# A change to a kernel

A Trainium2 kernel in raw Bass. Each change is traced through the code before it is run; then its result is given, and at the end why.

## The inputs

From the reference program:

~~~python
D_MODEL = 1024
BATCH = 1
SEQ = 256
DEPTH = 2
CHUNK = 64
QBLK = 128
A_HEADS = 4
A_DQK = 64
A_DV = 2 * A_DQK
B_HEADS = 4
B_DH = 128
C_HEADS = 4
C_DK = 128
C_DV = 256
ROPE_BASE = 10000.0
N_BRANCH = 3
D_FF = 2816
CONV_W = 3
LN_EPS = 1e-5
ALPHA = (2 * DEPTH) ** 0.25
BETA = (8 * DEPTH) ** -0.25
SPLITS = (A_HEADS * 2 * A_DQK, A_HEADS * 2 * A_DQK, A_HEADS * A_DV,
          B_HEADS * B_DH, B_HEADS * B_DH, B_HEADS * B_DH, B_HEADS,
          C_HEADS * C_DK, C_HEADS * C_DK, C_HEADS * C_DV, C_HEADS * C_DV,
          N_BRANCH * D_MODEL)
D_IN = int(sum(SPLITS))
SPLIT_IDX = tuple(int(v) for v in np.cumsum(SPLITS)[:-1])
N_MIXERS = 2
N_EVEN = (DEPTH + 1) // 2
N_ODD = DEPTH // 2
ALPHA_2 = (2.0 * DEPTH) ** 0.25
BETA_INIT = (8.0 * DEPTH) ** -0.25
GDN_K_HEADS = 4
GDN_V_HEADS = 8
GDN_HEAD_K = 128
GDN_HEAD_V = 128
GDN_KDIM = GDN_K_HEADS * GDN_HEAD_K
GDN_VDIM = GDN_V_HEADS * GDN_HEAD_V
GDN_CONV = 4
GDN_CHUNK = 64
GDN_QKV = 2 * GDN_KDIM + GDN_VDIM
def setup_inputs(seed=0):
    out = dict(first_inputs(seed))
    for name, value in second_inputs(seed + 1).items():
        if name != "x":
            out[name + "_2"] = value
    return out
def setup_inputs(seed=0):
    import zlib
    import numpy as np
    out = dict(_drawn_inputs(seed))
    spreads = {}
    factors = {'b_in': 4.112,
     'lam_q1': 43.81,
     'lam_k1': 5.207,
     'lam_q2': 8.0,
     'lam_k2': 5.32,
     'g_diff': 8.0,
     'g_ret': 8.0,
     'b_conv': 8.0,
     'a_norm_w_2': 18.332,
     'b_b_in_2': 5.057,
     'b_sinks_2': 8.0,
     'rel_bias_2': 3.052}
    for name, (base, spread) in spreads.items():
        noise = np.random.default_rng([zlib.crc32(name.encode()), seed]).standard_normal(out[name].shape)
        drawn = base * np.exp(spread * noise) if base else spread * noise
        out[name] = __import__('jax').numpy.asarray(drawn.astype(out[name].dtype))
    for name, factor in factors.items():
        out[name] = (out[name] * factor).astype(out[name].dtype)
    return out
~~~

## The kernel

This version passes the check below. Parts that the changes do not touch are left out, as marked.

~~~python
from contextlib import ExitStack
import math
import numpy as np
import concourse.bass as bass
from concourse import mybir
ALU = mybir.AluOpType
ACT = mybir.ActivationFunctionType
F32 = mybir.dt.float32
F32R = mybir.dt.float32r
AX = mybir.AxisListType.X
P = 128
S = 256
NT = S // P
D = 1024
KD = D // P
DEPTH = 2
# ... lines 17 to 27 left out
WQ_HEADS, WKV_HEADS, WD = 16, 2, 64
# ... lines 29 to 31 left out
NE = 8
FFE = 3584
NEG = -1.0e30
LAYERS = tuple(f"layer{l}" for l in range(DEPTH))
# ... lines 36 to 39 left out
def _halves(kind, n, halves=2):
# ... lines 41 to 43 left out
FRONT_SUMS = (2, 1, 3)
# ... lines 45 to 47 left out
        kind, c = ("A", n) if n < 3 else ("B", n - 3)
# ... lines 49 to 58 left out
NEXT = (2, 3, 0, 1)
W_LOADS = {
# ... lines 61 to 69 left out
ADA_LOADS = {part: [w for w in loads if w[0] == "next" or w[0] == "ada" and w[1] > 3] for part, loads in W_LOADS.items()}
# ... lines 71 to 75 left out
    rows = [("A", 0), ("adac", 0), ("lam", 0), ("ada", 4), ("A", 1), ("ada", 5), ("A", 2)]
    rows = rows if l else [("adac", 0)] + [r for r in rows if r[0] != "adac"]
# ... lines 78 to 90 left out
HALF = 2048
W_WIDTH = {"bf": 32, "ba": 128, "router": 64}
W_SLOTS, R_SLOTS, BANKS = 4, 4, 8
E_SLOTS, E_OVER, E_HIGHS = 9, 7, 6
# ... lines 95 to 183 left out
    half = C_DK // 2
# ... lines 185 to 206 left out
class Pass:
    def __init__(self, part, turn=None):
        self.part, self.turn = part, turn
    def value(self, per, k):
        for part, times in PASSES:
            if part == self.part:
                break
            assert times is not None or not per.get(part, 0)
            k += (times or 0) * per.get(part, 0)
        step = per.get(self.part, 0)
        return k if self.turn is None or step == 0 else self.turn * step + k
class Signal:
    def __init__(self, sem, name):
        self.sem, self.name, self.per, self.seen = sem, name, GIVEN.get(name, {}), {}
    def event(self, at):
        self.seen[at.part] = self.seen.get(at.part, 0) + 1
        return self.sem, 1
    def nth(self, at, k):
        return self.sem, at.value(self.per, k)
    def last(self, at):
        return self.nth(at, self.seen[at.part])
class Ring:
    def __init__(self, n, filled, freed, unit, order, count, start=None):
        self.n, self.filled, self.freed, self.unit = n, filled, freed, unit
        self.order, self.count, self.start = order, count, start or {}
# ... lines 232 to 235 left out
        slot = (i + self.start.get(at.part, 0)) % self.n
        return slot, i // self.n, self.users(slot)
    def slot(self, at, name):
        return self.place(at, name)[0]
    def vacant(self, at, name):
        slot, before, per = self.place(at, name)
        return self.freed[slot], at.value(per, before + 1)
    def fills(self, at, name):
        return self.filled[self.slot(at, name)], self.unit
    def full(self, at, name):
        slot, before, per = self.place(at, name)
        v = at.value(per, before + 1)
        return self.filled[slot], v * self.unit
    def part(self, at, name, k):
        sem, v = self.full(at, name)
        return sem, v - (self.unit - k) if k < self.unit else v
    def frees(self, at, name):
        return self.freed[self.slot(at, name)], 1
    def vacated(self, at, name):
        slot, before, per = self.place(at, name)
        return self.freed[slot], at.value(per, before + 2)
class Banks(Ring):
    def vacant(self, at, name):
        self.order[at.part].append(name)
        return super().vacant(at, name)
class Stream:
    def __init__(self, filled, freed, raised, lowered):
        self.filled, self.freed, self.raised, self.lowered = filled, freed, raised, lowered
    def slot(self, e, j):
        return (e * E_LOADS + j) % E_SLOTS if isinstance(e, int) else j % E_OVER
# ... lines 266 to 273 left out
    def vacant(self, e, j):
        return self.freed[self.slot(e, j)], self.turn(e, j, 1)
    def frees(self, e, j):
        return self.freed[self.slot(e, j)], 1
    def vacated(self, e, j):
        return self.freed[self.slot(e, j)], self.turn(e, j, 2)
    def fills(self, e, j):
        return self.filled[self.slot(e, j)], 16
    def full(self, e, j):
        return self.filled[self.slot(e, j)], self.turn(e, j, 1) * 16
# ... lines 284 to 287 left out
class Steps:
    def __init__(self):
        self.n, self.at = 0, None
    def count(self):
        self.n += 1
        return self.n
    def enter(self, part, turn=None):
        self.at, self.n = Pass(part, turn), 0
def program(nc, ins, out):
    ctx = ExitStack()
    with ctx:
        def sb(name, shape):
            return ctx.enter_context(nc.sbuf_tensor(name, shape, F32))
        def sem(name):
            return ctx.enter_context(nc.semaphore(name))
# ... lines 303 to 336 left out
        work = sb("work", [P, 1024])
# ... lines 338 to 344 left out
        spread = nc.dram_tensor("spread", (WQ_HEADS, P, 384), F32, kind="Internal").ap()
# ... lines 346 to 367 left out
        ada_acc = mod[:, 0:2, :]
# ... lines 369 to 381 left out
        ada_slots = view(18448, 2, HALF)
# ... lines 383 to 407 left out
        relrow = view(5632, 384)
        wbias = view(11776, WQ_HEADS, S)
# ... lines 410 to 445 left out
        csil = small[:, 226:234]
# ... lines 447 to 451 left out
        weights = Ring(W_SLOTS, [sem(f"weights_in{i}") for i in range(W_SLOTS)],
                       [sem(f"weights_freed{i}") for i in range(W_SLOTS)], 16, RING_LOADS,
                       {p: len(n) for p, n in RING_LOADS.items()}, RING_START)
        stream = Stream([sem(f"expert_in{i}") for i in range(E_SLOTS)],
                        [sem(f"expert_freed{i}") for i in range(E_SLOTS)],
                        sem("expert_raised"), sem("expert_lowered"))
# ... lines 458 to 485 left out
        def high_vacant(at, w):
            i = SPLIT[at.part].index(w)
            if i >= 2:
                return weights.vacated(at, SPLIT[at.part][i - 2])
            before = PASSES[[p for p, _ in PASSES].index(at.part) - 1][0]
            return weights.vacated(Pass(before), SPLIT[before][i - 2]) if SPLIT[before] else (weights.freed[i], 1)
        def raw(at, w):
            return W[:, weights.slot(at, w), :]
        def lows(at, w):
            return W_low[:, weights.slot(at, w), :]
        adas = Ring(2, [sem(f"ada_in{i}") for i in range(2)], [sem(f"ada_used{i}") for i in range(2)], 16,
                    ADA_LOADS, {p: len(n) for p, n in ADA_LOADS.items()})
        main_highs = Ring(2, [sem(f"high_ready{i}") for i in range(2)],
                          [sem(f"high_used{i}") for i in range(2)], 2, SPLIT,
                          {p: len(n) for p, n in SPLIT.items()})
        rows = Ring(R_SLOTS, [sem(f"rows_in{i}") for i in range(R_SLOTS)],
                    [sem(f"rows_freed{i}") for i in range(R_SLOTS)], 16, R_LOADS,
                    {p: len(n) for p, n in R_LOADS.items()})
        psum = Banks(BANKS, [sem(f"product_done{i}") for i in range(BANKS)],
                    [sem(f"bank_freed{i}") for i in range(BANKS)], 1, {p: [] for p, _ in PASSES}, JOBS)
# ... lines 506 to 511 stand in the diff
        ada_ready = sig("ada_ready")
        mod_ready = sig("mod_ready")
        c_silu = sig("c_silu")
        h_ready = sig("h_ready")
# ... lines 516 to 541 left out
        bias_made = sig("bias_made")
# ... lines 543 to 545 left out
        block = ctx.enter_context(nc.Block())
        @block.sync
        def _(sp):
            def load_weight(at, name, src):
                sp.wait_ge(*weights.vacant(at, name))
                n = W_WIDTH.get(name[0], HALF)
                sp.dma_start(raw(at, name)[:, 0:n], src[:, 0:n]).then_inc(*weights.fills(at, name))
# ... lines 553 to 583 left out
            def first_inputs():
                sp.dma_start(x[:, :, :], ins["x"].rearrange("(t p) d -> p t d", p=P)).then_inc(x_in, 16)
            def more_constants():
                sp.wait_ge(consts_in, 16)
                sp.dma_start(consts[:, 2 * P:], ins["constants"][:, 2 * P:]).then_inc(consts_in, 16)
            sp.dma_start(csil, ins["c_columns"]).then_inc(c_in, 16)
            sp.dma_start(consts[:, 0:2 * P], ins["constants"][:, 0:2 * P]).then_inc(consts_in, 16)
            for l in range(DEPTH):
                at = Pass(LAYERS[l])
                after = {("out", 0, 1): [("conv", 0)],
# ... lines 594 to 606 left out
            after = {("ba", 0, 0): [("lnc", 0), ("gconv", 0), ("gpar", 0)],
# ... lines 608 to 615 left out
            def load_expert(turn, j, e):
                sp.wait_ge(*stream.vacant(turn, j))
                sp.dma_start(expert_raw(turn, j), src[e, j]).then_inc(*stream.fills(turn, j))
            sp.wait_ge(*group_split.nth(at, 20))
            for e in range(NE):
                for j in range(E_LOADS):
                    if e == 0 and 3 <= j < 7:
                        sp.wait_ge(weights.freed[j - 3], Pass(EXPERTS[0]).value(weights.users(j - 3), 1))
# ... lines 624 to 627 left out
            sp.wait_ge(*plan_ready.nth(Pass(EXPERTS[0]), 1))
            n_over = sp.value_load(plan[0:1, 0:1], min_val=0, max_val=OVER)
            with sp.If(n_over):
                with sp.Fori(0, n_over) as i:
                    e = sp.value_load(plan[0:1, bass.ds(1 + i, 1)], min_val=0, max_val=NE - 1)
                    for j in range(E_LOADS):
                        load_expert(i, j, e)
            sp.wait_ge(stream.freed[8], stream.uses(8) + 1)
            at = Pass("end")
            for name in R_LOADS["end"]:
                load_row(at, name, row_source(at, name))
            for n in range(2):
                half = slice(n * 512, (n + 1) * 512)
# ... lines 641 to 667 stand in the diff
            at = None
            used = []
            def hand_back():
                while used:
                    w, job = used.pop()
                    pe.wait_ge(*psum.full(at, job))
                    pe.nop().then_inc(*weights.frees(at, w))
# ... lines 675 to 680 left out
            def chunk(name, w, src, kt, width, after=None, by_token=False):
                halves = (kt * width + HALF - 1) // HALF
                each = kt // halves
                for half in range(halves):
                    quarter = 2 * SPLIT[at.part].index(w + (half,)) + 1
# ... lines 686 to 688 left out
                    if half == 0:
                        acc = []
# ... lines 691 to 693 left out
                    for t in range(NT):
                        for k in range(each):
                            kk = half * each + k
                            if after is not None and k % 4 == 0:
                                group = t * 2 + kk // 4 if by_token else kk // 4 * NT + t
                                pe.wait_ge(*group_split.nth(at, after + group + 1))
# ... lines 700 to 709 left out
                    else:
                        last.then_inc(*weights.frees(at, w + (half,)))
# ... lines 712 to 716 left out
            def narrow(name, src, n, after=None):
                w, job = name + (0,), name + ("rows",)
                pe.wait_ge(*low_ready.nth(at, 2 * SPLIT[at.part].index(w) + 2))
# ... lines 720 to 722 left out
                for k in range(KD):
                    if after is not None and k % 4 == 0:
                        pe.wait_ge(*group_split.nth(at, after + 3 + k // 4))
# ... lines 726 to 738 left out
            def transposes(name, src, tiles, signal, first, waits_each=1, halves_each=0, by=None, quarters=None):
                hand_back()
                for q in quarters or range((tiles + 3) // 4):
                    for t in range(NT):
                        if signal is not None:
                            pe.wait_ge(*signal.nth(by or at, first + t * waits_each + q * halves_each))
# ... lines 745 to 786 left out
            def down(hid, tiles, between=lambda c: None):
                hand_back()
                jobs = [("down", t, n) for t in range(NT) for n in range(2)]
                acc = []
# ... lines 791 to 793 left out
                def row(k, j):
                    _, t, n = jobs[j]
# ... lines 796 to 819 left out
            def ada_first(c):
                pe.wait_ge(*psum.vacant(at, ("ada", c)))
                bank = banks[psum.slot(at, ("ada", c))]
                for half in range(2):
                    w = ("ada", c, half)
                    pe.wait_ge(*weights.full(at, w))
# ... lines 826 to 832 left out
                    if half == 0:
                        last.then_inc(*weights.frees(at, w))
# ... lines 835 to 837 left out
            def front_column(c):
                pe.wait_ge(*ada_ready.nth(at, FRONT_SUMS.index(c) + 1))
# ... lines 840 to 844 left out
            def ada_column(c):
                pe.wait_ge(*ada_ready.nth(at, c + 1 - ada_from))
                pe.wait_ge(*psum.vacant(at, ("ada", c)))
                bank = banks[psum.slot(at, ("ada", c))]
                for i in range(4):
                    a_ = c % 2 * 512 + i * P
                    last = mm(bank[:, i:i + 1], work[:, a_:a_ + P], ones[:, 0:1], start=True, stop=True)
                last.then_inc(*psum.fills(at, ("ada", c)))
            def ada_row(c):
                pe.wait_ge(*ada_ready.nth(at, c + 1 - ada_from))
# ... lines 855 to 858 left out
            def next_column(m):
                pe.wait_ge(*ada_ready.nth(at, 12 - ada_from + m + 1))
# ... lines 861 to 880 left out
            def attend_T(kind, h_, t, u, maps, src=None):
                hand_back()
                pe.wait_ge(*(probs if kind == "A" else exped).nth(at, u + 1))
# ... lines 884 to 902 left out
            pe.wait_ge(*c_silu.nth(Pass("start"), 1))
            for l in range(DEPTH):
                at = Pass(LAYERS[l])
                ada_from = 4 if l else 4 - len(FRONT_SUMS)
                if l:
                    norm_transposes("hT", 1, by=Pass(LAYERS[l - 1]))
                else:
# ... lines 910 to 912 left out
                    transposes("hT", x, KD, None, 0)
                    for c in FRONT_SUMS:
                        front_column(c)
# ... lines 916 to 924 stand in the diff
                narrow(("bf", 0), hTs, 4)
                def background():
                    for c in range(6):
                        yield from chunk(("C", c), ("C", c), hTs, KD, 512)
                    for c in range(6):
                        yield from chunk(("gate", c), ("gate", c), hTs, KD, 512)
                bg = background()
# ... lines 932 to 938 stand in the diff
                def scores_a(u):
                    h_, t = divmod(u, NT)
                    attend("A", h_, t, aT[:, h_, :], aT[:, 4 + h_, :], 2)
# ... lines 942 to 944 left out
                scores_a(0)
                for h_ in range(A_HEADS):
                    for t in range(NT):
# ... lines 948 to 956 stand in the diff
                            attend_out("A", ph, pt, u - 1, lambda m, kt: zA[:, kt, 1024 + ph * P:1024 + (ph + 1) * P], 1)
                        u += 1
                next(bg)
# ... lines 960 to 962 left out
                attend_out("A", 3, 1, u - 1, lambda m, kt: zA[:, kt, 1024 + 3 * P:1024 + 4 * P], 1)
# ... lines 964 to 1003 left out
                for _ in bg:
# ... lines 1005 to 1013 left out
                transposes("mT", mix, KD, h_ready, 1, 1, NT, quarters=(0,))
                run(c)
                transposes("mT", mix, KD, h_ready, 1, 1, NT, quarters=(1,))
                for n in range(2):
                    run(chunk(("out", n), ("out", n), mixTs, KD, 512, None if n else 12))
                norm_transposes("h2T", 0)
                def between_up(j):
                    if j == 12:
                        ada_row(10)
# ... lines 1023 to 1029 stand in the diff
            at = Pass("middle")
            norm_transposes("gxT", 1, by=Pass(LAYERS[-1]))
            narrow(("ba", 0), hTs, 16, 0)
            def qkv(i):
                quarter = 2 * SPLIT["middle"].index(("qkv", i, 0)) + 1
# ... lines 1035 to 1351 left out
            def expert(e, gather_next):
                done = []
                def hand_back_slot():
                    while done:
                        j, job = done.pop()
                        pe.wait_ge(*psum.full(at, job))
                        pe.nop().then_inc(*stream.frees(e, j))
# ... lines 1359 to 1366 left out
                for c in range(n):
                    pe.wait_ge(*psum.vacant(at, ("up", c)))
                    bank = banks[psum.slot(at, ("up", c))]
                    for half in range(2):
                        j = 2 * c + half
                        pe.wait_ge(*stream.is_lowered(e, j))
# ... lines 1373 to 1379 left out
                        if half == 0:
                            last.then_inc(*stream.frees(e, j))
# ... lines 1382 to 1395 left out
                acc = []
# ... lines 1397 to 1399 left out
                for k in range(FFE // P):
                    c, i = divmod(k, 2)
                    j = 2 * n + c
                    if i == 0:
                        pe.wait_ge(*stream.is_lowered(e, j))
# ... lines 1405 to 1415 left out
                    if i == 1 and k < FFE // P - 1:
                        last.then_inc(*stream.frees(e, j))
# ... lines 1418 to 1435 left out
            for e in range(NE - 1):
                at = Pass(EXPERTS[e])
                expert(e, True)
                chosen()
            at = Pass(EXPERTS[-1])
            expert(NE - 1, False)
            pe.wait_ge(*plan_ready.nth(Pass(EXPERTS[0]), 1))
            n_over = pe.value_load(plan[0:1, 0:1], min_val=0, max_val=OVER)
            with pe.If(n_over):
                with pe.Fori(0, n_over) as i:
                    at = Pass("over", i)
# ... lines 1447 to 1452 stand in the diff
            do = nc.scalar.activation
            def evacuate(jobs, dst, signal, scale=None):
                for job in jobs:
# ... lines 1456 to 1467 left out
            def raise_weight(at, w):
                if (at.part, w) not in EARLY:
                    act.wait_ge(*high_vacant(at, w))
                act.wait_ge(*weights.full(at, w))
                width = W_WIDTH.get(w[0], HALF)
                for cols in (slice(0, width // 2), slice(width // 2, width)):
                    do(high_slot(at, w)[:, cols], raw(at, w)[:, cols],
                       ACT.Copy).then_inc(main_highs.filled[main_highs.slot(at, w)], 1)
# ... lines 1476 to 1912 left out
            act.wait_ge(*plan_ready.nth(Pass(EXPERTS[0]), 1))
# ... lines 1914 to 1923 left out
        def _(dve):
            v = Steps()
            V = nc.vector
            tt, ts, stt = V.tensor_tensor, V.tensor_scalar, V.scalar_tensor_tensor
            def add_row(job, r, dst, width=512, plus=None):
                dve.wait_ge(*psum.full(v.at, job))
                bank = banks[psum.slot(v.at, job)]
                if plus is None:
                    tt(dst, bank[:, 0:width], r[:, 0:width], ALU.add).then_inc(*psum.frees(v.at, job))
                    dve.wait_ge(*psum.vacated(v.at, job))
                else:
                    stt(dst, bank[:, 0:width], plus, r[:, 0:width], ALU.add, ALU.add).then_inc(*psum.frees(v.at, job))
                    dve.wait_ge(*psum.vacated(v.at, job))
            def lower_weight(at, w):
                width = W_WIDTH.get(w[0], HALF)
                for n, cols in enumerate((slice(0, width // 2), slice(width // 2, width))):
                    dve.wait_ge(*main_highs.part(at, w, n + 1))
                    tt(lows(at, w)[:, cols], raw(at, w)[:, cols], high_slot(at, w)[:, cols].bitcast(F32),
                       ALU.subtract).then_inc(*low_ready.event(at))
            def low(n):
                for _ in range(n):
                    lower_weight(v.at, next(state["split"]))
# ... lines 1946 to 1948 left out
            def shifted(name, scale, shift, between=lambda q: None):
                for q in range(2):
# ... lines 1951 to 1957 left out
                    for t in range(NT):
# ... lines 1959 to 1961 left out
                        tt(hT_low[:, f, cols], hT[:, f, cols], hT_high[:, f, cols].bitcast(F32), ALU.subtract
                           ).then_inc(*group_split.event(v.at))
                    between(q)
            def lower_slot(e, j):
                dve.wait_ge(*stream.is_raised(e, j))
                tt(expert_low(e, j), expert_raw(e, j), expert_high(j).bitcast(F32), ALU.subtract
                   ).then_inc(stream.lowered, 1)
            def low_tiles(name, n, dst, first=0):
                for q in range(first, n):
                    for t in range(NT):
# ... lines 1972 to 1981 left out
                        dve.nop().then_inc(*group_split.event(v.at))
            def front_sum(c):
                acc = front_acc[c]
                for f in range(KD):
                    w = ("ada", c, f // 4)
                    if f % 4 == 0:
                        dve.wait_ge(*weights.full(v.at, w))
                    part = raw(v.at, w)[:, f % 4 * 512:(f % 4 + 1) * 512]
                    if f == 0:
                        i = ts(acc, part, csil[:, 0:1], None, ALU.mult)
                    else:
                        i = stt(acc, part, csil[:, f:f + 1], acc, ALU.mult, ALU.add)
                    i.then_inc(dve_done, 1)
                    dve.wait_ge(dve_done, v.count())
# ... lines 1996 to 2044 stand in the diff
                bank = banks[psum.slot(v.at, ("next", m))]
                d = modc[:, 4 * c:4 * c + 4]
                stt(d, bank[:, 0:4], 1.0 if c in (2, 3) else 0.0, d, ALU.add, ALU.add
                    ).then_inc(*psum.frees(v.at, ("next", m)))
                dve.wait_ge(*psum.vacated(v.at, ("next", m)))
            def fold(g, b, sh, sc, to):
# ... lines 2051 to 2054 left out
                tt(modc[:, to + 8:to + 16], modc[:, to + 8:to + 16], modc[:, sh:sh + 8], ALU.add).then_inc(dve_done, 1)
                dve.wait_ge(dve_done, v.count())
            def ada_in(c):
                if c in (4, 5, 10, 11):
                    dve.wait_ge(*rows.full(v.at, ("ada", c)))
                    r = R[:, rows.slot(v.at, ("ada", c)), :]
                    add_row(("ada", c), r, mod[:, (4, 5, 10, 11).index(c), :])
                    dve.nop().then_inc(*rows.frees(v.at, ("ada", c)))
                    return
                dve.wait_ge(*psum.full(v.at, ("ada", c)))
                bank = banks[psum.slot(v.at, ("ada", c))]
                n = (c if c < 4 else c - 2) * 4
                m = modc[:, n:n + 4]
                if c == 0:
                    tt(m, bank[:, 4:8], m, ALU.add).then_inc(dve_done, 1)
                    dve.wait_ge(dve_done, v.count())
                stt(m, bank[:, 0:4], 1.0 if c in (2, 3, 8, 9) else 0.0, m, ALU.add, ALU.add
                    ).then_inc(*psum.frees(v.at, ("ada", c)))
                dve.wait_ge(*psum.vacated(v.at, ("ada", c)))
# ... lines 2074 to 2088 left out
            def stat(t):
                V.bn_aggr(meanvar[:, t, :], stats[:, 2 * t:2 * t + 2, :]).then_inc(dve_done, 1)
                dve.wait_ge(dve_done, v.count())
                ts(inv[:, t:t + 1], meanvar[:, t, 1:2], EPS, None, ALU.add).then_inc(*var_ready.event(v.at))
# ... lines 2093 to 2110 left out
            def scale_x(at, name, n, signal=None):
# ... lines 2112 to 2116 left out
                tt(half, half, g.unsqueeze(1).to_broadcast([P, NT, 512]), ALU.mult).then_inc(*rows.frees(at, (name, f"g{n}")))
                dve.wait_ge(*rows.vacated(at, (name, f"g{n}")))
                tt(half, half, b.unsqueeze(1).to_broadcast([P, NT, 512]), ALU.add).then_inc(*rows.frees(at, (name, f"b{n}")))
# ... lines 2120 to 2122 left out
            def residual(jobs, gate, alpha, last=True):
                for job in jobs:
# ... lines 2125 to 2128 left out
                    if gate is None:
                        stt(dst, dst, alpha, bank[:, :], ALU.mult, ALU.add).then_inc(*psum.frees(v.at, job))
                        dve.wait_ge(*psum.vacated(v.at, job))
                    else:
                        tt(work[:, 0:512], bank[:, :], mod[:, gate + n, :], ALU.mult).then_inc(*psum.frees(v.at, job))
                        dve.wait_ge(*psum.vacated(v.at, job))
                        stt(dst, dst, alpha, work[:, 0:512], ALU.mult, ALU.add).then_inc(dve_done, 1)
# ... lines 2136 to 2186 left out
            def hidden_conv(n, hid, taps, between):
# ... lines 2188 to 2199 left out
                for j in range(n):
# ... lines 2201 to 2204 left out
                    stt(c[:, 1:S], u[:, 0:S - 1], taps[:, n + j:n + j + 1], c[:, 1:S], ALU.mult, ALU.add).then_inc(dve_done, 1)
                    dve.wait_ge(dve_done, v.count())
                    stt(c[:, 2:S], u[:, 0:S - 2], taps[:, j:j + 1], c[:, 2:S], ALU.mult, ALU.add).then_inc(*hid_pre.event(v.at))
# ... lines 2208 to 2216 left out
            def mask(kind, h_, t, u, maps, scale, bias):
                K = (t + 1) * P
                b = u % 2
                for m in range(maps):
# ... lines 2221 to 2223 left out
                    stt(scores[:, b, m, 0:K], bank[:, 0:K], scale, bias(m, K), ALU.mult, ALU.add).then_inc(*psum.frees(v.at, job))
# ... lines 2225 to 2233 left out
            for l in range(DEPTH):
# ... lines 2235 to 2273 left out
                def take_chunk(kind, c, dst, signal):
                    dve.wait_ge(*rows.full(v.at, (kind, c)))
                    r = R[:, rows.slot(v.at, (kind, c)), :]
                    for t in range(NT):
                        add_row((kind, c, t), r, dst(t))
# ... lines 2279 to 2298 stand in the diff
                                      ).then_inc(*rows.frees(v.at, ("adac", 0)))
                        dve.wait_ge(*rows.vacated(v.at, ("adac", 0)))
# ... lines 2301 to 2307 stand in the diff
                tt(logf[:, 0:8].rearrange("p (t h) -> p t h", t=NT),
                   banks[psum.slot(v.at, ("bf", 0))][:, 0:8].rearrange("p (t h) -> p t h", t=NT),
                   r[:, 0:4].unsqueeze(1).to_broadcast([P, NT, 4]), ALU.add).then_inc(*psum.frees(v.at, ("bf", 0)))
# ... lines 2311 to 2317 stand in the diff
                        r = R[:, rows.slot(v.at, (kind, c)), :]
                        for t in range(NT):
                            add_row((kind, c, t), r, dst(t))
                        dve.nop().then_inc(*rows.frees(v.at, (kind, c)))
# ... lines 2322 to 2325 left out
                    for c in range(6):
                        part = (zCqk, zCv, zCg)[c // 2]
                        one("C", c, lambda t: part[:, t, (c % 2) * 512:(c % 2 + 1) * 512])
                        yield
                    for c in range(6):
                        g = (gA, gB, gC)[c // 2]
                        one("gate", c, lambda t: g[:, t, (c % 2) * 512:(c % 2 + 1) * 512])
                        yield
# ... lines 2334 to 2350 left out
                def log_forget():
                    stt(t8, f8, -1.0, f8, ALU.mult, ALU.min).then_inc(dve_done, 1)
# ... lines 2353 to 2356 left out
                    ts(t8, t8, 1.0, None, ALU.add).then_inc(dve_done, 1)
# ... lines 2358 to 2361 left out
                    stt(f8, f8, 0.0, t8, ALU.min, ALU.subtract).then_inc(dve_done, 1)
# ... lines 2363 to 2365 left out
                def spread_forget():
                    for t in range(NT):
                        V.tensor_copy(forget[:, t, :, :], f3[:, t, :].unsqueeze(2).to_broadcast([P, B_HEADS, S])).then_inc(dve_done, 1)
# ... lines 2369 to 2380 left out
                def mask_a(u):
                    mask("A", u // NT, u % NT, u, 2, A_DQK ** -0.5, lambda m, K: blocks[:, 2 * P - K:2 * P])
# ... lines 2383 to 2385 left out
                for u in range(8):
# ... lines 2387 to 2394 left out
                    dve.wait_ge(dve_done, v.count())
                    ts(scores[:, b, 1, 0:K], scores[:, b, 1, 0:K], rsum[:, b, 1:2], None, ALU.mult).then_inc(dve_done, 1)
                    dve.wait_ge(dve_done, v.count())
# ... lines 2398 to 2411 stand in the diff
                    if u == 4:
                        fold(32, 40, 16, 24, 64)
                    if u == 5:
# ... lines 2415 to 2418 left out
                def sums_a():
                    for t in range(NT):
                        sq = work[:, 0:512]
# ... lines 2422 to 2425 left out
                        if t == NT - 1:
                            ts(invs, invs, 1.0 / P, EPS, ALU.mult, ALU.add).then_inc(*var_ready.event(v.at))
                            dve.wait_ge(*var_ready.last(v.at))
                def scale_a():
# ... lines 2430 to 2432 left out
                    for t in range(NT):
                        ya = yA[:, t, :].rearrange("p (h f) -> p h f", h=A_HEADS)
                        tt(ya, ya, invs[:, 4 * t:4 * t + 4].unsqueeze(2).to_broadcast([P, A_HEADS, P]), ALU.mult).then_inc(dve_done, 1)
                        dve.wait_ge(dve_done, v.count())
                        stt(yA[:, t, :], yA[:, t, :], lam[:, 3:4], g, ALU.mult, ALU.mult).then_inc(*y_ready.event(v.at))
                        dve.wait_ge(*y_ready.last(v.at))
                    dve.nop().then_inc(*rows.frees(v.at, ("gdiff", 0)))
                def rotate(t, s):
# ... lines 2441 to 2455 left out
                    tt(t2, w[0], w[2], ALU.add).then_inc(dve_done, 1)
# ... lines 2457 to 2511 left out
                ts(invs, meanvar[:, 0:8, 1], EPS, None, ALU.add).then_inc(*var_ready.event(v.at))
# ... lines 2513 to 2534 left out
                def gated(b_, n, signal=None):
                    g = (gA, gB, gC)[b_]
                    for t in range(NT):
# ... lines 2538 to 2544 left out
                        else:
                            tt(work[:, 0:512], bank[:, :], g[:, t, cols], ALU.mult).then_inc(*psum.frees(v.at, job))
# ... lines 2547 to 2565 left out
                gated(2, 0, h_ready)
# ... lines 2567 to 2569 left out
                gated(2, 1, h_ready)
# ... lines 2571 to 2577 left out
                def keep_taps(q):
                    if q == 0:
                        dve.wait_ge(*rows.full(v.at, ("conv", 0)))
                        V.tensor_copy(taps_kept[:, :], R[:, rows.slot(v.at, ("conv", 0)), 0:88]
                                      ).then_inc(*rows.frees(v.at, ("conv", 0)))
                        dve.wait_ge(*rows.vacated(v.at, ("conv", 0)))
# ... lines 2584 to 2611 stand in the diff
                    fold(48, 56, 0, 8, 80)
                low_next(LAYERS[l + 1] if l + 1 < DEPTH else "middle", 1)
                residual(DOWN, 2, ALPHA)
                second_norm()
# ... lines 2616 to 2619 left out
            v.enter("middle")
            state["std"], state["group"], state["split"] = 0, 0, iter(SPLIT["middle"][1:])
            shifted_rows("gxT", modc[:, 48:56], modc[:, 56:64], lambda q: low(q))
            for n in range(2):
                scale_x(Pass(LAYERS[-1]), "ln2", n)
# ... lines 2625 to 2642 left out
            stt(t16, decays, -1.0, decays, ALU.mult, ALU.min).then_inc(*g_gate.event(v.at))
# ... lines 2644 to 2653 left out
            def spread_decays(t):
                V.tensor_copy(gplus[t], spread8(d16[:, t, :]))
                ts(gminus[t], spread8(d16[:, t, :]), -1.0, None, ALU.mult).then_inc(*g_spread.event(v.at))
# ... lines 2657 to 2665 left out
            for n, p in enumerate(QKV):
# ... lines 2667 to 2682 left out
                if n == 1:
                    dve.wait_ge(*g_gated.nth(v.at, 1))
                    ts(t16, t16, 1.0, None, ALU.add).then_inc(*g_gate.event(v.at))
                    low(1)
                if n == 2:
                    dve.wait_ge(*g_gated.nth(v.at, 2))
                    stt(decays, decays, 0.0, t16, ALU.max, ALU.add).then_inc(dve_done, 1)
# ... lines 2690 to 2756 left out
            def first(t):
# ... lines 2758 to 3044 left out
            V.tensor_copy(work[:, 0:3 * NE], bank[:, 0:3 * NE]).then_inc(*psum.frees(v.at, ("count", 0)))
# ... lines 3046 to 3050 left out
            index = const("slots")
# ... lines 3052 to 3065 left out
            def list_over():
                more, number = work[:, 64:64 + NE], work[:, 72:72 + NE]
# ... lines 3068 to 3234 left out
    at = 0
# ... lines 3236 to 3247 left out
        ada = _columns(i["w_ada"][l])
# ... lines 3249 to 3329 left out
def kernel(**inputs):
# ... lines 3331 to 3334 left out
    ins = {n: nc.dram_tensor("in_" + n, a.shape, F32, kind="ExternalInput").ap() for n, a in arrays.items()}
# ... lines 3336 to 3339 left out
~~~

## The check

Each version is built for the chip and then run in the instruction-level simulator with its race detector on. The run must end, and the outputs must be finite and agree with the reference within bounds. A version can fail by a data race, a semaphore race, a deadlock, NaN or inf, wrong values, a read of memory that it has not written, or a refusal by the build. The simulator fills memory that was never written with NaN and refuses most reads of bytes that still belong to an earlier tile. The race detector takes semaphore waits and drains, with what follows from them, as order. Queue order serves between TensorE's matmuls and transposes, except in the row-tile case below; on another engine it does not order a compute instruction's write after an earlier compute instruction's read, whatever the distance. It also counts as data races, when nothing orders them, two engines on one PSUM bank and 32-partition quadrant, reads included; two matmuls from different row tiles of one tiling mode into one bank and quadrant; and two Pool instructions in which different Q7 cores both read or both write the same 16 partitions, the cores being counted from each operand's start partition. A wait on an engine's compute instruction covers its earlier compute instructions. Most reads of SBUF or PSUM bytes last written under another tensor's name are refused, padding included.

## Change 1, to the kernel above

~~~diff
--- before.py
+++ after.py
@@ -506,6 +506,7 @@
         consts_in, x_in, c_in = sem("consts_in"), sem("x_in"), sem("c_in")
         out_written, bias_out, bias_in = sem("out_written"), sem("bias_out"), sem("bias_in")
         pe_step, act_done, dve_done = sem("pe_step"), sem("act_done"), sem("dve_done")
+        pool_done = sem("pool_done")
         low_ready = sig("low_ready")
         group_high = sig("group_high")
         group_split = sig("group_split")
@@ -641,27 +642,6 @@
                 sp.wait_ge(*h_ready.nth(at, n + 1))
                 sp.dma_start(out.rearrange("(t p) d -> p t d", p=P)[:, :, half], x[:, :, half]).then_inc(out_written, 16)
             sp.wait_ge(out_written, 32)
-        @block.gpsimd
-        def _(pool):
-            for s in weights.freed + stream.freed + main_highs.freed + adas.freed + rows.freed + psum.freed:
-                pool.sem_inc(s, 1)
-            for p in LAYERS:
-                at = Pass(p)
-                for name in ADA_LOADS[p]:
-                    if name == ("ada", 4, 0) and p == LAYERS[0]:
-                        pool.wait_ge(*weights.full(at, ("A", 0, 0)))
-                    if name == ("ada", 10, 0):
-                        pool.wait_ge(*group_split.nth(at, 20))
-                    pool.wait_ge(*adas.vacant(at, name))
-                    n = W_LOADS[p].index(name)
-                    pool.dma_start(ada_slots[:, adas.slot(at, name), :], ins["w_" + p][n]).then_inc(*adas.fills(at, name))
-            at = Pass("middle")
-            pool.wait_ge(*bias_made.nth(at, 1))
-            pool.dma_start(spread, relrow[0:WQ_HEADS, :].unsqueeze(1).to_broadcast([WQ_HEADS, P, 384])
-                           ).then_inc(bias_out, 16)
-            pool.wait_ge(bias_out, 16)
-            shifted = bass.AP(spread.tensor, P - 1, [[383, P], [P * 384, WQ_HEADS], [1, S]])
-            pool.dma_start(wbias, shifted).then_inc(bias_in, 16)
         @block.tensor
         def _(pe):
             mm, turn_over = nc.tensor.matmul, nc.tensor.transpose
@@ -916,9 +896,9 @@
                 for n in range(6):
                     kind, c = ("A", n) if n < 3 else ("B", n - 3)
                     run(chunk((kind, c), (kind, c), hTs, KD, 512, 0 if n == 0 else None, l > 0))
-                    if n in (1, 3, 4, 5):
+                    if n > 1:
                         hand_back()
-                        {1: ada_row, 3: ada_row}.get(n, ada_column)({1: 4, 3: 5, 4: 6, 5: 7}[n])
+                        (ada_row if n < 4 else ada_column)(n + 2)
                     if n == 3:
                         pe.wait_ge(*zA_ready.nth(at, 6))
                         transposes("aT", zA, 8, None, 0)
@@ -932,7 +912,6 @@
                 next(bg)
                 hand_back()
                 narrow_turned(("bf", 0), 4)
-                ada_column(8)
                 pe.wait_ge(consts_in, 32)
                 pe.wait_ge(*qkT_ready.nth(at, 4))
                 u = 0
@@ -948,9 +927,9 @@
                         if u < 7:
                             scores_a(u + 1)
                         next(bg)
-                        if u == 4:
+                        if u in (0, 2):
                             hand_back()
-                            ada_column(9)
+                            ada_column(8 + u // 2)
                         attend_T("A", h_, t, u, 1)
                         if u:
                             ph, pt = divmod(u - 1, NT)
@@ -1023,7 +1002,7 @@
                     if j == 18:
                         ada_row(11)
                 def between_down(c):
-                    if l + 1 < DEPTH and c in (0, 3, 6, 8):
+                    if l + 1 < DEPTH and c in (1, 3, 6, 8):
                         next_column((c + 1) // 3)
                 up(FF1 // P, 16, between_up)
                 down(hid1, FF1 // P, between_down)
@@ -1447,6 +1426,68 @@
                     gather()
                     chosen()
                     expert(i, False)
+        @block.gpsimd
+        def _(pool):
+            pooled = Steps()
+            pool_ts, pool_tt = nc.gpsimd.tensor_scalar, nc.gpsimd.tensor_tensor
+            def load_ada(at, name):
+                pool.wait_ge(*adas.vacant(at, name))
+                n = W_LOADS[at.part].index(name)
+                pool.dma_start(ada_slots[:, adas.slot(at, name), :], ins["w_" + at.part][n]
+                               ).then_inc(*adas.fills(at, name))
+            def sum_chunk(at, chunk_, acc, more):
+                for half in range(2):
+                    w = chunk_ + (half,)
+                    pool.wait_ge(*adas.full(at, w))
+                    part = ada_slots[:, adas.slot(at, w), :].rearrange("p (k n) -> p k n", k=4)
+                    for k in range(4):
+                        f = 4 * half + k
+                        d = acc if f == 0 else part[:, k, :]
+                        pool_ts(d, part[:, k, :], csil[:, f:f + 1], None, ALU.mult).then_inc(pool_done, 1)
+                        pooled.count()
+                    pool.wait_ge(pool_done, pooled.n)
+                    for k in range(4):
+                        if 4 * half + k:
+                            pool_tt(acc, acc, part[:, k, :], ALU.add).then_inc(pool_done, 1)
+                            pool.wait_ge(pool_done, pooled.count())
+                    pool.nop().then_inc(*adas.frees(at, w))
+                    if half:
+                        pool.nop().then_inc(*ada_ready.event(at))
+                    after = ADA_LOADS[at.part].index(w) + 2
+                    if after < len(ADA_LOADS[at.part]) and ADA_LOADS[at.part][after][:2] not in (("ada", 10),):
+                        load_ada(at, ADA_LOADS[at.part][after])
+            for s in weights.freed + stream.freed + main_highs.freed + adas.freed + rows.freed + psum.freed:
+                pool.sem_inc(s, 1)
+            for p in LAYERS:
+                at = Pass(p)
+                if p == LAYERS[0]:
+                    pool.wait_ge(*weights.full(at, ("A", 0, 0)))
+                for name in ADA_LOADS[p][0:2]:
+                    load_ada(at, name)
+                if p == LAYERS[0]:
+                    pool.wait_ge(*ada_ready.nth(at, len(FRONT_SUMS)))
+                else:
+                    pool.wait_ge(*h_ready.nth(Pass(LAYERS[0]), 8))
+                for c in range(4, 10):
+                    acc = work[:, c % 2 * 512:c % 2 * 512 + 512]
+                    if c > 5 or p == LAYERS[0] and c == 5:
+                        pool.wait_ge(*psum.full(at, ("ada", c - 2)))
+                    sum_chunk(at, ("ada", c), acc, c < 9)
+                pool.wait_ge(*group_split.nth(at, 20))
+                chunks = [("ada", 10), ("ada", 11)] + [("next", c) for c in NEXT if p != LAYERS[-1]]
+                for name in ADA_LOADS[p][12:14]:
+                    load_ada(at, name)
+                for m, chunk_ in enumerate(chunks):
+                    if m > 1:
+                        pool.wait_ge(*psum.full(at, chunks[m - 2] if m < 4 else ("next", m - 4)))
+                    sum_chunk(at, chunk_, ada_acc[:, m % 2, :], m < len(chunks) - 1)
+            at = Pass("middle")
+            pool.wait_ge(*bias_made.nth(at, 1))
+            pool.dma_start(spread, relrow[0:WQ_HEADS, :].unsqueeze(1).to_broadcast([WQ_HEADS, P, 384])
+                           ).then_inc(bias_out, 16)
+            pool.wait_ge(bias_out, 16)
+            shifted = bass.AP(spread.tensor, P - 1, [[383, P], [P * 384, WQ_HEADS], [1, S]])
+            pool.dma_start(wbias, shifted).then_inc(bias_in, 16)
         @block.scalar
         def _(act):
             a = Steps()
@@ -1996,49 +2037,6 @@
                     if f % 4 == 3:
                         dve.nop().then_inc(*weights.frees(v.at, w))
                 dve.nop().then_inc(*ada_ready.event(v.at))
-            def first_steps():
-                for c in range(4, 10):
-                    acc = work[:, c % 2 * 512:c % 2 * 512 + 512]
-                    if c > 5:
-                        dve.wait_ge(*psum.full(v.at, ("ada", c - 2)))
-                    for f in range(KD):
-                        w = ("ada", c, f // 4)
-                        if f % 4 == 0:
-                            dve.wait_ge(*adas.full(v.at, w))
-                        part = ada_slots[:, adas.slot(v.at, w), f % 4 * 512:(f % 4 + 1) * 512]
-                        if f == 0:
-                            i = ts(acc, part, csil[:, 0:1], None, ALU.mult)
-                        else:
-                            i = stt(acc, part, csil[:, f:f + 1], acc, ALU.mult, ALU.add)
-                        i.then_inc(dve_done, 1)
-                        dve.wait_ge(dve_done, v.count())
-                        if f % 4 == 3:
-                            dve.nop().then_inc(*adas.frees(v.at, w))
-                        if f == KD - 1:
-                            dve.nop().then_inc(*ada_ready.event(v.at))
-                        yield
-            def ada_steps(l):
-                chunks = [("ada", 10), ("ada", 11)] + [("next", c) for c in NEXT if l + 1 < DEPTH]
-                for m, (kind, c) in enumerate(chunks):
-                    acc = ada_acc[:, m % 2, :]
-                    if m > 1:
-                        dve.wait_ge(*psum.full(v.at, chunks[m - 2] if m < 4 else ("next", m - 4)))
-                    for f in range(KD):
-                        w = (kind, c, f // 4)
-                        if f % 4 == 0:
-                            dve.wait_ge(*adas.full(v.at, w))
-                        part = ada_slots[:, adas.slot(v.at, w), f % 4 * 512:(f % 4 + 1) * 512]
-                        if f == 0:
-                            i = ts(acc, part, csil[:, 0:1], None, ALU.mult)
-                        else:
-                            i = stt(acc, part, csil[:, f:f + 1], acc, ALU.mult, ALU.add)
-                        i.then_inc(dve_done, 1)
-                        dve.wait_ge(dve_done, v.count())
-                        if f % 4 == 3:
-                            dve.nop().then_inc(*adas.frees(v.at, w))
-                        if f == KD - 1:
-                            dve.nop().then_inc(*ada_ready.event(v.at))
-                        yield
             def next_in(m):
                 c = NEXT[m]
                 dve.wait_ge(*psum.full(v.at, ("next", m)))
@@ -2279,20 +2277,13 @@
                         if signal is not None:
                             dve.nop().then_inc(*signal.event(v.at))
                     dve.nop().then_inc(*rows.frees(v.at, (kind, c)))
-                first = first_steps()
-                def sums(n):
-                    for _ in range(n):
-                        next(first, None)
                 for n in range(6):
                     kind, c = ("A", n) if n < 3 else ("B", n - 3)
                     z, ready = (zA, zA_ready) if n < 3 else (zB, zB_ready)
-                    low(1)
-                    sums(3)
-                    low(1)
+                    low(2)
                     take_chunk(kind, c, lambda t: z[:, t, c * 512:(c + 1) * 512], ready)
-                    if n in (1, 3, 4, 5):
-                        ada_in({1: 4, 3: 5, 4: 6, 5: 7}[n])
-                    sums(3 if n else 5)
+                    if n > 1:
+                        ada_in(n + 2)
                     if l and n == 0:
                         dve.wait_ge(*rows.full(v.at, ("adac", 0)))
                         V.tensor_copy(modc[:, 16:64], R[:, rows.slot(v.at, ("adac", 0)), 16:64]
@@ -2301,7 +2292,6 @@
                     if n == 0:
                         lam_row()
                 low(1)
-                sums(2)
                 dve.wait_ge(*rows.full(v.at, ("bf", 0)))
                 r = R[:, rows.slot(v.at, ("bf", 0)), :]
                 dve.wait_ge(*psum.full(v.at, ("bf", 0)))
@@ -2311,7 +2301,6 @@
                 dve.wait_ge(*psum.vacated(v.at, ("bf", 0)))
                 dve.nop().then_inc(*rows.frees(v.at, ("bf", 0)))
                 low(1)
-                ada_in(8)
                 def background():
                     def one(kind, c, dst):
                         dve.wait_ge(*rows.full(v.at, (kind, c)))
@@ -2398,14 +2387,12 @@
                     stt(scores[:, b, 0, 0:K], scores[:, b, 0, 0:K], rsum[:, b, 0:1],
                                       scores[:, b, 1, 0:K], ALU.mult, ALU.add).then_inc(*probs.event(v.at))
                     dve.wait_ge(*probs.last(v.at))
-                    if u == 4:
-                        ada_in(9)
+                    if u in (1, 3):
+                        ada_in(8 + u // 2)
                     if u % 2 == 0:
                         next(bg)
                     if u:
                         a_out(u - 1)
-                    if u < 4:
-                        sums(2)
                     low(1)
                     if u in (2, 3, 4):
                         next(forgets)
@@ -2584,28 +2571,23 @@
                         dve.nop().then_inc(*taps_ready.event(v.at))
                     low(q)
                 shifted_rows("h2T", modc[:, 64:72], modc[:, 72:80], keep_taps)
-                steps_ = ada_steps(l)
                 def between_up(j):
                     if j < 2:
                         scale_x(v.at, "ln1", j)
                         return
-                    for _ in range(2 if j > 13 and j % 2 else 1):
-                        next(steps_, None)
-                    if j == 17:
+                    if j == 14:
                         ada_in(10)
                     if j == 20:
                         ada_in(11)
                 hidden_conv(FF1 // P, hid1, taps_kept, between_up)
                 for c in range(FF1 // 256 - 2):
                     low(1)
-                    for _ in range(3):
-                        next(steps_, None)
                     if c == 0 and l + 1 < DEPTH:
                         dve.wait_ge(*rows.full(v.at, ("nextc", 0)))
                         V.tensor_copy(modc[:, 0:16], R[:, rows.slot(v.at, ("nextc", 0)), 0:16]
                                       ).then_inc(*rows.frees(v.at, ("nextc", 0)))
                         dve.wait_ge(*rows.vacated(v.at, ("nextc", 0)))
-                    if l + 1 < DEPTH and c in (1, 5, 8):
+                    if l + 1 < DEPTH and c in (2, 5, 8):
                         next_in(c // 3)
                 if l + 1 < DEPTH:
                     next_in(3)
~~~

### Trace

1. Hunks in order.
 - New semaphore `pool_done`.
 - The old Pool block (initial `sem_inc`s, ada DMAs, spread/bias DMAs) is removed.
 - PE, n loop: `hand_back` and ada jobs 4..7 move to n=2..5. `ada_column(8)` moves to u=0, `ada_column(9)` to u=2. `next_column` moves from c=0 to c=1.
 - A new Pool block follows the tensor block. It sums chunks into `work` halves or `ada_acc`, using `ada_slots`, `csil`, `adas`, `ada_ready` and `psum.full`.
 - DVE: `first_steps` and `ada_steps` are removed, with their `adas.full`/`psum.full` waits, frees and events. `ada_in` moves to n=2..5, u=1 and u=3. `ada_in(10)` moves from j=17 to j=14. `next_in(0)` moves from c=1 to c=2.

2. Tracing order. `Banks.vacant` appends job names as the PE body is traced, and Pool's `psum.full(at, ("ada", c - 2))` looks them up. The Pool block now stands after the tensor block, so the names exist. The initial `sem_inc`s still begin Pool's own stream.

3. Load indices. `ADA_LOADS[p]` holds parts of ada 4..11 and, for layer 0, next; the `W_LOADS` order is left out. With two halves each in ascending order, `[0:2]` is ada 4 and `[12:14]` is ada 10. Halves 0 and 1 of ada 9 give `after` = 12 and 13, both ada 10, excluded. Half 0 of ada 10 gives 14 = ada 11. Layer 1 ends at length 16. Each load is issued once and in order.

4. `adas` ring. Load 0 uses slot 0, freed >= 1 from the initial increment. After summing load 0 the nop makes freed[0] 2, and load 2 waits for 2. The nop stands behind `pool.wait_ge(pool_done, ...)` for the last add, so the DMA overwrites nothing still in use. For half 0, k=0 has no add, but `wait_ge(pool_done, pooled.n)` covers its multiply.

5. Sum arithmetic. Half 0: acc = part0*c0, parts 1..3 are scaled in place, one wait, then three adds each followed by a wait. Half 1: four in-place scalings and four adds. That is 15 increments per chunk, and `pooled` is never reset, so values grow 15, 30, ... as the semaphore does. All eight products enter. Every operand is fp32 SBUF starting at partition 0, with no PSUM, so the same Q7 core owns each partition throughout.

6. Does Pool read `csil` before its silu? Layer 0 waits `ada_ready.nth(at, 3)`, which DVE raises after reading the same `csil` in `front_sum`. The order reaches Pool through that wait.

7. Two writers of `ada_ready`. DVE gives 1..3 in layer 0; Pool's first event comes after its wait for 3, so Pool gives 4 onward. PE waits c+1-1 = 4 for c=4. In layer 1, `ada_from` is 4 and Pool alone counts from 1. The totals are unchanged, and no value can be met by the wrong increment.

8. Overwriting `work` while PE reads it. c=6 waits ada 4 full, c=7 ada 5, c=8 ada 6, c=9 ada 7, each covering the matmuls that read that half. c=5 in layer 0 waits ada 3. c=4 waits only for the third front sum. Does `front_acc` use the lower half? Its definition is left out, so that is not decided. Layer 1 waits `h_ready` 8 of layer 0: mix transposes use 1..4 and two norms would take 5..8, so 8 follows the DOWN residual that used `work[:, 0:512]`.

9. Other DVE users of `work`. Formerly DVE order protected it. Visible users in the layers are `residual`, `sums_a` and `gated`, all after u=3. There `ada_in(9)` waits ada 9's product, which needed Pool's last sum. `lam_row` runs at n=0 while Pool may write c=5 into the upper half; its body is left out. The old lower accumulator was alive across `lam_row`, so that half was safe. `a_out(0)` comes after `ada_in(8)` at u=1, so the lower half is already released there.

10. `ada_acc` is `mod[:, 0:2, :]`, also the gate rows for the out residual. Pool waits `group_split` 20, the last h2T group, which lies after that residual. m=2 waits ada 10 full, m=3 ada 11, m=4 `("next", 0)`, m=5 `("next", 1)`. Layer 1's `ada_in(4)` writes `mod` after `next_in(3)`. This is closed by PE's products.

11. `ada_slots` aliases arena space. Pool's last use for c=9 precedes ada_ready, PE and `ada_in(9)` at u=3, no later than the old u=4. Ada 10's load still waits for group 20. Layer 1's first loads are gated by `adas.vacant`, as their predecessors were.

12. Weights. n=1 loses its `hand_back`. Would A0 half 1 stay held? `high_vacant` for A1 half 1 (entry 3) waits for entry 1's weight vacated. The old n=0 had no `hand_back`, and the A1 chunk still had to finish. So, unless `EARLY` exempts that entry, the hidden part of `chunk` must release held slots itself. The same holds for A2 to B0. A hang here would need a special case the printed lines do not show.

13. Row ring, four slots, layer 1 order A0, adac, lam, ada4, A1, ada5, A2, then presumably B0 at index 7, slot 3. It needs ada4 freed, now after A2. A2 is index 6, slot 2, freed by lam, so it loads first. B0 then loads, B0 is consumed, and ada5 is freed. Where SP issues the B0 row among weights is left out; a place before A2's weights would hang.

14. Jobs against consumers. PE n=2: A2 then ada 4; DVE likewise, through n=5. PE issues ada 8 at u=0 ahead of `attend_T(0)`; DVE takes it at u=1. Ada 9: PE u=2, DVE u=3. Before DVE frees either bank PE need not wrap eight jobs onto it, since the later PE work that DVE needs first is fewer than eight jobs. `next_column` at c=1,3,6,8 gives (c+1)//3 = 0,1,2,3; `next_in` at 2,5,8 gives 0,1,2, then 3. Ada 10 is PE j=12, DVE j=14; ada 11 is 18 and 20. The cycle does not form.

15. Removed DVE waits. The dropped `adas.full` waits are replaced by DMA → Pool → `ada_ready` → PE → `ada_in`. `low(1)` twice becomes `low(2)`: same total, same order before `take_chunk`.

16. Weighing. No printed line gives a fault. The riskiest access is Pool's `acc` write into `work` beside DVE; it is closed at its start by the `ada_ready`/`h_ready` waits and at its end by `ada_in(9)` at u=3, apart from unseen users in the front of the layer. A race there ranks first among the residual risks, the row ring second. The forecast is a pass.

Verdict before the run: it passes the check (chance of passing: 77 in 100).

### Result

The version passed the check. It also gave the right result on a Trainium2 chip.

## Why change 1 passed

A near version failed with a data race:

~~~text
RaceCondition: Single-core race (core 0)
READ(work) without proper synchronization with prior op WRITE(work) which is Pool instruction #212, but this READ is only synchronized with Pool instructions through #209.
Prior Instruction I-19244 :  PL TensorScalarPtr wait:S[ada_in0]>=208 out=[dt.float32@work_set:[[1024, 128], [1, 512]]] in=[dt.float32@arena_set+18448:[[22544, 128], [1, 512]], dt.float32@small_set+226:[[256, 128], [1, 1]]] op0=AluOpType.mult reverse0=False op1=AluOpType.bypass reverse1=False apply_transpose=False is_tensor_scalar_addr=False is_scalar_tensor_tensor=False is_tensor_tensor_scan=False negate_second_output=False  update:S[pool_done]++1
[cut]
~~~

From that version to this one:

~~~diff
--- before.py
+++ after.py
@@ -1461,5 +1461,4 @@
             for p in LAYERS:
                 at = Pass(p)
-                pooled.enter(p)
                 if p == LAYERS[0]:
                     pool.wait_ge(*weights.full(at, ("A", 0, 0)))
~~~

The easiest place to break is the `pool_done` count, which must keep pace with a semaphore that is never lowered in the printed code.

Each chunk gives 7 + 8 = 15 increments. Layer 0 sums 12 chunks, so `pool_done` stands at 180 when layer 1 begins. `pooled = Steps()` is made once and only `pooled.count()` changes it. The first layer 1 wait, `pool.wait_ge(pool_done, pooled.n)`, therefore asks for 184, which only the four new multiplies can supply.

The near version had `pooled.enter(p)`, and `enter` sets `self.n` to 0. That wait then asks for 4, which 180 already meets, so nothing orders the multiplies before the adds.

The message fits. `S[ada_in0]>=208` is 13 × 16, the thirteenth fill of slot 0. Layer 0 gives that slot 12 fills, so the write is layer 1's first multiply into `work`. The reader is cut from the message; it is likely the first `pool_tt(acc, acc, ...)`.

The deciding facts come from the code (the count) and from the message (the missing order). The checker's rule is that waits give order and that queue order on Pool does not. The near version on a chip: not run.

The trace in hindsight. The forecast was right. Step 5 decided it: "`pooled` is never reset, so values grow 15, 30, ... as the semaphore does" is exactly what the near version breaks. It took one clause, and the last step named the `work` write beside DVE as riskiest instead.



Steps 8 (`front_acc`, the place of `h_ready` 8), 9 (`lam_row`), 12 (the inside of `chunk`), 13 (where SP loads the B0 row) and 14 (bank wrap) rested on left-out lines or a guess. The pass settles all of them for the checker: no race on `work` and no hang. The correct chip run shows no harm in that run.

To carry over. When work moves to an engine with its own step counter and completion semaphore, check that the counter is reset only where the semaphore is lowered too. Compute the first wait of the second pass against the value the semaphore already holds.
